# A change to a kernel

A Trainium2 kernel in raw Bass. Each change is traced through the code before it is run; then its result is given, and at the end why.

## The inputs

From the reference program:

~~~python
D_MODEL = 2048
BATCH = 1
SEQ = 256
DEPTH = 1
N_META = 16
SB_HEADS = 8
SB_HEAD_DIM = D_MODEL // 16
SB_WIDTH = SB_HEADS * SB_HEAD_DIM
POOL_WINDOWS = (2, 4, 8, 16)
POOL_GROUPS = len(POOL_WINDOWS)
POOL_WIDTH = D_MODEL // 2
POOL_GROUP_DIM = POOL_WIDTH // POOL_GROUPS
Q_BLOCK = 128
RMS_EPS = 1e-6
IN_SIZES = (SB_WIDTH, SB_WIDTH, SB_WIDTH, SB_WIDTH, POOL_WIDTH, POOL_WIDTH, D_MODEL, D_MODEL)
IN_COLS = sum(IN_SIZES)
CHUNK = 64
RET_HEADS = 8
RET_DK = D_MODEL // 16
RET_DV = D_MODEL // RET_HEADS
GDN_HEADS = 16
GDN_DK = D_MODEL // GDN_HEADS
GDN_DV = D_MODEL // GDN_HEADS
CONV_K = 4
XATTN_HEADS = 4
XATTN_DH = D_MODEL // XATTN_HEADS
MEM_TOKENS = 256
D_FF = 4 * D_MODEL
ROPE_THETA = 10000.0
NORM_EPS = 1e-6
GDN_QKV = 2 * GDN_HEADS * GDN_DK + GDN_HEADS * GDN_DV
IN_SPLITS = (RET_HEADS * RET_DK, RET_HEADS * RET_DK, RET_HEADS * RET_DV, RET_HEADS * RET_DV,
             GDN_QKV, GDN_HEADS, GDN_HEADS, GDN_HEADS * GDN_DV, D_MODEL, D_MODEL)
def setup_inputs(seed=0):
    out = dict(first_inputs(seed))
    for name, value in second_inputs(seed + 1).items():
        if name != "x":
            out[name + "_2"] = value
    return out
def setup_inputs(seed=0):
    import zlib
    import numpy as np
    out = dict(_drawn_inputs(seed))
    spreads = {}
    factors = {'norm_gain': 4.155,
     'norm_mix_g_2': 3.348,
     'ret_gn_g_2': 8.0,
     'gdn_norm_g_2': 8.0,
     'norm_x_g_2': 8.0,
     'norm_mem_g_2': 8.0,
     'norm_ffn_g_2': 13.912,
     'norm_final_g_2': 7.729}
    for name, (base, spread) in spreads.items():
        noise = np.random.default_rng([zlib.crc32(name.encode()), seed]).standard_normal(out[name].shape)
        drawn = base * np.exp(spread * noise) if base else spread * noise
        out[name] = jnp.asarray(drawn.astype(out[name].dtype))
    for name, factor in factors.items():
        out[name] = (out[name] * factor).astype(out[name].dtype)
    return out
~~~

## The kernel

This version passes the check below. Parts that the changes do not touch are left out, as marked.

~~~python
import numpy as np
import concourse.bass as bass
from concourse import mybir
ALU = mybir.AluOpType
ACT = mybir.ActivationFunctionType
F32 = mybir.dt.float32
F32R = mybir.dt.float32r
I32 = mybir.dt.int32
P = P_ = 128
D = 2048
NT = 16
T = 256
META = 16
L = T + META
# ... lines 15 to 18 left out
    def add(tag, i, src, c0, nu=2, r0=0, kt=8, nc=256):
        out.append((tag, i, src, r0, c0, nu, kt, nc))
# ... lines 21 to 78 left out
TURNS = {("u", 0), ("rq", 0), ("mk", 0), ("wo2", 0), ("xq", 0), ("xo", 0), ("f1", (0, 0))}
VEC = {}
for _name, _n in (("norm_gain", 16), ("final_gain", 16), ("norm_mix_g_2", 16), ("norm_x_g_2", 16),
                  ("norm_mem_g_2", 16), ("norm_ffn_g_2", 16), ("norm_final_g_2", 16), ("pool_scale", 8),
                  ("ret_gn_g_2", 16), ("gdn_norm_g_2", 1), ("conv_w_2", 192), ("dt", 16), ("alog", 16)):
    VEC[_name] = (sum(n for _, n in VEC.values()), _n)
# ... lines 85 to 92 stand in the diff
    c = np.zeros((P, NCON), np.float32)
    p = np.arange(P)[:, None]
    f = np.arange(P)[None, :]
    same = (p // 64) == (f // 64)
# ... lines 97 to 103 stand in the diff
    }
    for d in (1, 2, 4, 8, 16, 32):
        r, g = p % 64, f[:, 0:64]
        tab[f"m{d}"] = -1.0 * ((r // (2 * d) == g // (2 * d)) & (g % (2 * d) >= d) & (r % (2 * d) < d))
    for name, v in tab.items():
        o, n = CON[name]
# ... lines 110 to 124 left out
        self.places, self.turn, self.freed, self.held = list(places), 0, {}, set()
    def take(self):
        while True:
            self.turn += 1
            p = self.places[self.turn % len(self.places)]
            if p not in self.held:
                return p, self.freed.get(p)
    def free(self, p, name, value):
        self.held.discard(p)
        self.freed[p] = (name, value)
class Plan:
    def __init__(self):
        self.steps, self.at, self.n = [], {}, {}
    def up(self, name, by=1):
        self.n[name] = self.n.get(name, 0) + by
        return self.n[name]
    def add(self, stage, key, **values):
        self.steps.append((stage, key))
        self.at[stage, key] = values
        return values
RAW, SPL = 3, 3
COLS = [(0, 256, 0), (256, 400, 112), (400, 416, 240)]
def make_plan():
    P = Plan()
    up, add, at = P.up, P.add, P.at
    order = pairs()
    main, side, tmp = Ring([0, 1]), Ring([2, 3, 4, 5]), Ring([0, 1, 2, 3])
    units = [(pi, k, order[pi][6], order[pi][7]) for pi, k in unit_order(order)]
    P.units, P.pairs = units, []
# ... lines 154 to 166 left out
    def lo_to(n):
        while done["lo"] < min(n, 2 * len(units)):
            j, k = divmod(done["lo"], 2)
            done["lo"] += 1
            hi_to(j + 1)
            add("lo", (j, k))
            if k == 1:
                load_to(j + 1 + RAW)
    tasks = []
# ... lines 176 to 179 left out
    def drain():
        while tasks:
            slot()
    waiting = []
    def begin(kind, tag, ready):
        t, idx, src, r0, c0, nu, kt, nc = order[done["pair"]]
        assert t == tag, (t, tag)
        done["pair"] += 1
        bank, freed = main.take()
        P.pairs.append({"kind": kind, "tag": tag, "idx": idx, "nu": nu, "kt": kt, "nc": nc, "bank": bank, "freed": freed, "ready": ready})
        return P.pairs[-1]
    def unit(half=False, hooks={}, lazy=False, first=None, last=None):
# ... lines 192 to 214 left out
    def pair(kind, tag, ready, evac, half=False, lazy=False, hooks={}, defer=False):
        p = begin(kind, tag, ready)
        full = done["unit"] + p["nu"]
        def read():
            name, value = evac(tag, p["idx"], p["bank"], full)
            main.free(p["bank"], name, value)
        for k in range(p["nu"]):
            end = k == p["nu"] - 1
            unit(half, hooks, lazy and end, read_late if k == 0 else None, (lambda: waiting.append(read)) if end and defer else read if end else None)
    def turns(kind, two, ready, half=False, hooks={}):
        ps = [(begin(kind, tag, ready), evac) for tag, evac in two]
        full = done["unit"] + 3
        def read(n):
            def f():
                p, evac = ps[n]
                name, value = evac(p["tag"], p["idx"], p["bank"], full + n)
                main.free(p["bank"], name, value)
            return f
        for k in range(4):
            unit(half, hooks, first=read_late if k == 0 else None, last=read(k - 2) if k > 1 else None)
    def evac(stage, idx, b, full, by="ev", **more):
        s = 0 if stage in ("u", "k", "v", "gab", "res", "rv", "rg", "gta", "gz", "gtb") else up("sum")
        return add(stage, idx, b=b, full=full, sum=s, ev=up(by), **more)
    def emptied(r):
        return ("sum", r["sum"]) if r["sum"] else ("ev", r["ev"])
# ... lines 240 to 287 left out
    P.sum0 = up("nrm_vec")
    add("fold0", 0)
    b, f = side.take()
    add("r0s", 0, b=b, bf=f, full=up("nrm_pe"))
    lo_to(8)
# ... lines 293 to 309 stand in the diff
    for j in range(2, 4):
        pair("W", "u", phase1, ev_u, hooks=hooks)
    def ev_gp(tag, j, bs, full):
        t, f = tmp.take()
        r = evac("gp", j, bs, full, t=t, tf=f, sig=up("sig"), g=up("gated"))
        tmp.free(t, "gated", r["g"])
        return emptied(r)
    for j in range(4):
        pair("T", "gp", phase1, ev_gp)
    def g_mix():
        for g in range(4):
            b, bf = side.take()
            t, tf = tmp.take()
# ... lines 323 to 327 left out
    def ev_plain(stage):
        def f(tag, j, bs, full):
            return emptied(evac(stage, j, bs, full))
        return f
# ... lines 332 to 347 left out
    drain()
# ... lines 349 to 351 left out
    def g_att(h):
        b, bf = side.take()
# ... lines 354 to 360 left out
        b, bf = side.take()
        r = add("att_o", h, b=b, bf=bf, full=up("att_pe"), o=up("att_out"))
        side.free(b, "att_out", r["o"])
# ... lines 364 to 369 stand in the diff
                h += 1
            slots += 1
            for x in list(live):
# ... lines 373 to 379 stand in the diff
        def f(tag, j, bs, full):
            t, tf = tmp.take()
            gate[0] = t
            return emptied(evac(stage, j, bs, full, t=t, tf=tf, sig=up("sig")))
        return f
    def ev_pu(tag, j, bs, full):
# ... lines 386 to 392 left out
    drain()
    P.pu_end = done["unit"]
    def ev_ga(tag, j, bs, full):
        t, tf = tmp.take()
# ... lines 397 to 418 left out
    P.layer1 = P.n["a_lo"]
    phase2 = ("a_lo", [at["a2", k // 2]["lo"] for k in range(NT)])
    late = []
    def nrm(name, k, first, twice=False):
        t, tf = tmp.take() if not first else (None, None)
# ... lines 424 to 434 left out
    P.xlast = {}
    def ev_res(stage, names):
        def f(tag, idx, bs, full):
            j = idx[1] if isinstance(idx, tuple) else idx
            r = evac("res", (stage, idx), bs, full, j=j, before=P.xlast.get(j))
            P.xlast[j] = r["ev"]
            if names:
                late.append(j)
                if 1 < len(late) and j < 7:
                    nrm_add(names, late.pop(0))
            return emptied(r)
# ... lines 446 to 448 left out
    def finish(name, by="row"):
        b, bf = side.take()
# ... lines 451 to 461 left out
        def f():
            for k in keys:
                add(stage, k, used=last, res=res, hi=up("a_hi"), lo=up("a_lo"))
        return {(last, 0): f}
    def hooks_for(j, stage, res, keys, nu=2):
# ... lines 467 to 482 left out
    def second_half(stage, res, keys, then=None):
        keys, used = list(keys), done["unit"]
        def f(part):
            def g():
                for k in keys[part::2]:
                    add(stage, k, used=used, **res, hi=up("a_hi"), lo=up("a_lo"))
                if then and not part:
                    then()
            return g
        return {(used, 1): f(0), (used + 1, 0): f(1)}
    phase3 = ("a_lo", Ready("a3", 1))
    hooks3 = second_half("a3", {"res": "wo"}, range(8, NT), lambda: flush(("n1", "n2")))
# ... lines 495 to 499 left out
        P.mixed = up("nrm_vec")
# ... lines 501 to 503 left out
        b, bf = side.take()
        r = add("mixf", 0, b=b, bf=bf, full=up("nrm_pe"), a=up("nrm_act", 2), r=up("nrm_vec", 4))
        side.free(b, "nrm_vec", r["r"] - 3)
        P.mix_ready = r["r"]
        yield
        finish("tok", "token")
        P.tok_ready = at["fin", "tok"]["r"]
# ... lines 511 to 517 left out
    P.xn = {}
    tasks.append(g_factors())
    def g_gab(t):
        yield
        b, bf = side.take()
# ... lines 523 to 527 left out
        b, bf = side.take()
        r = add("gab2", 0, b=b, bf=bf, full=up("gab_pe"), a=up("gab_act", 3), v=up("gab_vec"))
        side.free(b, "gab_act", r["a"] - 1)
        yield
    def ev_token_gate(stage, then):
        def f(tag, h, bs, full):
# ... lines 534 to 561 stand in the diff
        for e in range(2):
            b, bf = side.take()
            r = add("rsc", (h, e), b=b, bf=bf, full=up("ret_pe"), v=up("ret_vec"))
            side.free(b, "ret_vec", r["v"])
# ... lines 566 to 573 left out
        side.free(b1, "ret_vec", r["v"])
        normed.add(h)
        yield
    normed = set()
    def g_rtr(h):
        while h not in normed:
# ... lines 580 to 585 stand in the diff
            side.free(b, "ret_m", r["m"])
# ... lines 587 to 596 stand in the diff
    def ev_gab(tag, j, bs, full):
        t, tf = tmp.take()
        r = evac("gab", j, bs, full, t=t, tf=tf)
        tmp.held.add(t)
        tasks.append(g_gab(t))
        return emptied(r)
    pair("G", "gab", phase3, ev_gab, half=True)
    P.cacc, P.used = None, {}
    def ev_conv(n):
        def f(tag, h, bs, full):
            if h == 0 and n == 0:
                add("begin_gdn", 0)
            r = evac("conv", (h, n), bs, full)
            tasks.append(g_conv(n, h))
            return emptied(r)
        return f
    def g_conv(n, h):
# ... lines 614 to 616 left out
        t, tf = tmp.take()
# ... lines 618 to 631 left out
        b, bf = side.take()
        r = add("cvn", (h, n), t=t, b=b, bf=bf, full=up("cnv_pe"), a=up("cnv_act", 2))
        side.free(b, "cnv_act", r["a"] - 1)
        P.cacc = ("cnv_pe", r["full"])
# ... lines 636 to 647 left out
    def g_gdn(h):
        b1, f1 = side.take()
        b2, f2 = side.take()
# ... lines 651 to 664 left out
        b2, f2 = side.take()
# ... lines 666 to 671 left out
        for d in (2, 4, 8, 16, 32):
# ... lines 673 to 680 left out
            b2, f2 = side.take()
# ... lines 682 to 693 left out
        for ch in range(4):
# ... lines 695 to 702 left out
            b2, f2 = side.take() if ch < 3 else (None, None)
            assert ch or not h or h - 1 in ended
            r = add("g_o", (h, ch), b1=b1, f1=f1, b2=b2, f2=f2, p=up("gdn_pe"), ps=up("gdn_pe") if ch < 3 else 0,
                    s=up("gdn_vec", 2) if ch < 3 else 0, o=up("gdn_vec"))
            if ch < 3:
                side.free(b2, "gdn_vec", r["s"])
            side.free(b1, "gdn_vec", r["o"])
# ... lines 710 to 717 stand in the diff
        add("g_end", h, v=up("gdn_vec", 4))
        yield
# ... lines 720 to 754 left out
    def ev_act(stage):
        def f(tag, j, bs, full):
            return "eva", add(stage, j, b=bs, full=full, ev=up("eva", 4))["ev"]
        return f
# ... lines 759 to 765 stand in the diff
    phase5 = ("a_lo", Ready("a4", 2))
    ev_wo2 = ev_res("wo2", ("n3",))
    turns("T", (("wo2", ev_wo2), ("wo2", ev_wo2)), phase5, hooks=hooks5)
    for j in range(2, 8):
        pair("T", "wo2", phase5, ev_wo2, lazy=j == 7, hooks=hooks_for(j == 7, "a5", "wo2", range(8)))
# ... lines 771 to 787 left out
        b, bf = side.take()
# ... lines 789 to 793 left out
        b, bf = side.take()
# ... lines 795 to 808 left out
    P.xq_end = done["unit"]
# ... lines 810 to 816 left out
    P.xo_end = done["unit"]
# ... lines 818 to 820 left out
    P.b_end = None
# ... lines 822 to 841 left out
    def ev_f1(tag, i, bs, full):
        t, tf = tmp.take()
# ... lines 844 to 856 left out
        P.b_end = done["unit"]
    add("fin5", 0, s=up("nrm_vec"), a=up("nrm_act", 2), r=up("nrm_vec", 4))
    for i in range(4):
        for by, key in (("act", (i // 2, i % 2)), ("vec", (2 + i // 2, i % 2))):
# ... lines 861 to 863 left out
def program(nc, A):
    P = make_plan()
    at, units = P.at, P.units
    sems = {}
    def S(name):
        if name not in sems:
            sems[name] = nc.alloc_semaphore("s_" + name)
        return sems[name]
# ... lines 872 to 874 left out
    def place(off, shape, dt=F32, name=None):
        made[0] += 1
        return nc.alloc_sbuf_tensor_at(name or f"t{made[0]}", shape, dt, offset=off)
# ... lines 878 to 896 left out
    con_off = ar.off
    con = ar.get([P_, NCON], F32, "con")
    vec = ar.get([P_, NVEC], F32, "vec")
    tmps, tmps_r = [], []
# ... lines 901 to 916 left out
    r0 = ar.get([P_, L], name="r0")
# ... lines 918 to 941 left out
    cosb = ar.get([P_, T], name="cosb")
    sinb = ar.get([P_, T], name="sinb")
    dec = ar.get([P_, 8, 384], name="dec")
    ret_at = ar.off
    rqk = [[ar.get([P_, 2, T], name=f"rqk{2 * i + n}") for n in range(2)] for i in range(2)]
    rr = [ar.get([P_, 2, T], name=f"rr{i}") for i in range(2)]
    rv = [ar.get([P_, 2, 512], name=f"rv{i}") for i in range(2)]
    Gt = [ar.get([P_, 2, 512], name=f"Gt{i}") for i in range(2)]
# ... lines 950 to 961 left out
    ang = ar.get([P_, T], name="ang")
# ... lines 963 to 971 left out
    def block(where, name, shape=(P_, 4, 128)):
# ... lines 973 to 980 left out
    gz = [block(vpos, "gz_0", (P_, 512))]
# ... lines 982 to 991 left out
    gz.append(ar.get([P_, 512], name="gz_1"))
    osum = ar.get([P_, 4], name="osum")
    ors = ar.get([P_, 4], name="ors")
    elast = [ar.get([P_, 4, 2], name=f"elast{i}") for i in range(2)]
    mrow = ar.get([P_, T], name="mrow")
# ... lines 997 to 1003 stand in the diff
    ar = Arena(rest_at)
    ar.get([P_, 1024])
# ... lines 1006 to 1024 left out
    bank = {i: nc.alloc_psum_tensor(f"bank{i}", [P_, 512], F32) for i in range(2, 6)}
    def C(name):
        o, n = CON[name]
        return con[:, o:o + n]
    def V(name, i, n=1):
        o = VEC[name][0]
        return vec[:, o + i:o + i + n]
    def two(x):
        return x.rearrange("p (a b) -> p a b", a=2)
    def flat(x):
        return x.rearrange("p a b -> p (a b)")
    def f2(x):
        return x[:, :, :].rearrange("p a b -> p (a b)")
# ... lines 1038 to 1060 left out
    s2 = sinb[:, :].unsqueeze(1).broadcast_to([P_, 2, T])
# ... lines 1062 to 1068 left out
    def tensor_program(q):
        asked = {}
        def free(f):
            if f:
                q.wait_ge(S(f[0]), f[1])
        def ones_sum(r, src, n):
            q.matmul(bank[r["b"]][:, 0:n], C("ones"), src, start=True, stop=True, skip_group_check=True).then_inc(S("nrm_pe"), 1)
        def mm_group(out, lhsT, rhs, start=True, stop=True):
            return q.matmul(out, lhsT, rhs, start=start, stop=stop, skip_group_check=True)
# ... lines 1078 to 1089 left out
        def mm(key):
            j, half = key
# ... lines 1092 to 1188 left out
        def s_mixf(_, r):
# ... lines 1190 to 1192 left out
        def s_gab1(_, r):
            free(r["bf"])
            q.wait_ge(S("ev"), at["gab", 0]["ev"])
            for k in range(2):
                ins = transpose(bank[r["b"]][:, 32 * k:32 * (k + 1)], tmps[r["t"]][0:32, k * 128:(k + 1) * 128], C("ident")[0:32, 0:32])
            ins.then_inc(S("gab_pe"), 1)
        def s_gab2(_, r):
            free(r["bf"])
            q.wait_ge(S("gab_vec"), at["gab1", 0]["v"])
            for k in range(2):
# ... lines 1203 to 1213 stand in the diff
            q.wait_ge(S("ret_vec"), at["rope", (h, 1)]["v"])
            mm_group(bank[r["b"]][:, 0:256], rr[1][:, e, 0:128], rr[0][:, e, :])
            mm_group(bank[r["b"]][:, 256:384], rr[1][:, e, 128:256], rr[0][:, e, 128:256]).then_inc(S("ret_pe"), 1)
        def s_rav(h, r):
# ... lines 1218 to 1220 left out
            q.wait_ge(S("ret_vec"), at["rsc", (h, 1)]["v"])
# ... lines 1222 to 1227 left out
            ins.then_inc(S("ret_pe"), 1)
        def s_rtr(key, r):
            h, e = key
            free(r["bf"])
            q.wait_ge(S("ret_vec"), at["rgt", h]["v"])
# ... lines 1233 to 1235 left out
            ins.then_inc(S("ret_pe"), 1)
        def s_cvn(key, r):
            free(r["bf"])
            q.wait_ge(S("ones_r"), 1)
            q.wait_ge(S("cnv_act"), at["cvq", key]["a"])
            mm_group(bank[r["b"]][:, :], ones_r[:, :], cacc_r[:, :], start=True, stop=False)
            q.wait_ge(S("cnv_vec"), at["cvl", key]["lo"])
            mm_group(bank[r["b"]][:, :], ones_r[:, :], tmps_r[r["t"]][:, :], start=False, stop=True).then_inc(S("cnv_pe"), 1)
# ... lines 1244 to 1246 left out
        def s_g_dec(h, r):
# ... lines 1248 to 1250 left out
            q.wait_ge(S("gab_vec"), at["gab1", 0]["v"])
# ... lines 1252 to 1265 left out
        def s_g_inv0(h, r):
# ... lines 1267 to 1275 left out
        def s_g_up(key, r):
# ... lines 1277 to 1287 left out
        def s_g_down(key, r):
# ... lines 1289 to 1339 left out
        def s_g_tr(h, r):
            free(r["bf"])
            q.wait_ge(S("gdn_vec"), at["g_end", h]["v"])
# ... lines 1343 to 1377 left out
        def s_xt(key, r):
            g, m = key
            free(r["bf"])
            q.wait_ge(S("ev"), P.xlast[2 * g + 1])
            for i in range(4):
# ... lines 1383 to 1389 stand in the diff
        q.wait_ge(S("warm"), 1)
        for _ in range(6):
            mm_group(bank[2][:, 0:256], tmps[0][:, 0:128], tmps[0][:, 0:256])
        for stage, key in P.steps:
# ... lines 1394 to 1397 left out
    def scalar_program(q):
        def free(f):
            if f:
                q.wait_ge(S(f[0]), f[1])
# ... lines 1402 to 1420 left out
        def s_a1(k, r):
# ... lines 1422 to 1427 left out
            q.activation(Ahi[:, k * L:(k + 1) * L], hs[:, k, :], ACT.Copy, scale=V("norm_gain", k)).then_inc(S("a_hi"), 1)
        def s_sq0(j, r):
# ... lines 1430 to 1432 left out
            q.activation(dst[:, :], flat(hs[:, 2 * j:2 * j + 2, :]), ACT.Square).then_inc(S("nrm_act"), 1)
        def rsqrt(out, in_, scale, eps, name, value):
            q.activation(out, in_, ACT.Ln, scale=scale, bias=eps).then_inc(S(name), 1)
            q.wait_ge(S(name), value - 1)
            q.activation(out, out, ACT.Exp, scale=-0.5).then_inc(S(name), 1)
# ... lines 1438 to 1482 left out
        def s_nrm(key, r):
# ... lines 1484 to 1501 left out
            if name == "n2":
                for m in range(2):
                    q.activation(dst[:, m * T:(m + 1) * T], src[:, m * T:(m + 1) * T], ACT.Square,
                                 scale=V("final_gain", 2 * k + m)).then_inc(S("nrm_act"), 1)
            else:
                q.activation(dst[:, :], src, ACT.Square).then_inc(S("nrm_act"), 1)
# ... lines 1508 to 1516 left out
        def s_mixf(_, r):
            q.wait_ge(S("nrm_pe"), r["full"])
            rsqrt(rs2, bank[r["b"]][:, 0:T], 1.0 / D, C("eps12"), "nrm_act", r["a"])
        def gained(stage, scale):
            def f(k, r):
                if stage == "a3":
                    q.wait_ge(S("nrm_vec"), at["begin2", 0]["g12"])
                q.wait_ge(S("w_used"), r["used"])
                q.wait_ge(S("ev"), at["res", (r["res"], k // 2)]["ev"])
                q.activation(Ahi[:, k * T:(k + 1) * T], X[:, k, :], ACT.Copy, scale=scale(k)).then_inc(S("a_hi"), 1)
            return f
# ... lines 1528 to 1534 stand in the diff
            q.activation(beta[:, :, :], b[:, :, 16:32], ACT.Sigmoid).then_inc(S("gab_act"), 1)
            q.activation(gtm2[:, :, :], gtm[:, :, :], ACT.Abs).then_inc(S("gab_act"), 1)
            q.wait_ge(S("gab_act"), r["a"] - 3)
            q.activation(gtm2[:, :, :], gtm2[:, :, :], ACT.Exp, scale=-1.0).then_inc(S("gab_act"), 1)
            q.wait_ge(S("gab_act"), r["a"] - 2)
            q.activation(gtm2[:, :, :], gtm2[:, :, :], ACT.Ln, bias=1.0).then_inc(S("gab_act"), 1)
            q.activation(ea[:, :], V("alog", 0, 16), ACT.Exp).then_inc(S("gab_act"), 1)
        def s_gab2(_, r):
# ... lines 1543 to 1548 left out
        def token_sigmoid(gate):
            def f(h, r):
                for m in range(2):
                    t = tmps[r["t"][m]][:, :]
                    if gate:
                        free(r["tf"][m])
                    q.wait_ge(S("ev"), r["ev"])
                    q.activation(t, gate(h, m) if gate else t, ACT.Sigmoid).then_inc(S("sig"), 1)
            return f
        def s_rtr(key, r):
            h, e = key
            q.wait_ge(S("ret_pe"), r["full"])
            for d in range(2):
                k = 4 * h + 2 * e + d
                q.activation(Macc2[:, k, :], bank[r["b"]][:, d * T:(d + 1) * T], ACT.Copy, scale=V("ret_gn_g_2", k)).then_inc(S("ret_m"), 1)
        def s_rav(h, r):
            q.wait_ge(S("ret_vec"), r["v"])
            rsqrt(rsd[:, :], mv[:, :, 1], 1.0, C("eps5"), "ret_act", r["a"])
        def s_begin_gdn(_, r):
            q.wait_ge(S("ret_m"), RET_END)
            q.activation(ones_r[:, :], C("ones"), ACT.Copy).then_inc(S("ones_r"), 1)
        def s_cvs(key, r):
            free(r["tf"])
            q.wait_ge(S("cnv_vec"), at["cv1", key]["v"])
            q.activation(tmps[r["t"]][:, :], f2(cacc), ACT.Sigmoid).then_inc(S("cnv_act"), 1)
        def s_cvq(key, r):
            q.wait_ge(S("cnv_vec"), r["z"])
            s = tmps[r["t"]][:, :]
            q.activation(s, f2(qkv[key[1]]), ACT.Square).then_inc(S("cnv_act"), 1)
            q.wait_ge(S("cnv_act"), r["a"] - 1)
            q.activation(cacc_r[:, :], s, ACT.Copy).then_inc(S("cnv_act"), 1)
        def s_cvn(key, r):
            q.wait_ge(S("cnv_pe"), r["full"])
            rsqrt(tmps[r["t"]][:, :], bank[r["b"]][:, :], 1.0, C("eps6"), "cnv_act", r["a"])
        def s_g_dec(h, r):
            if h:
                q.wait_ge(S("gdn_vec"), at["g_up", (h - 1, 4)]["v"])
                q.wait_ge(S("gdn_act"), at["g_dec", h - 1]["el"])
            q.wait_ge(S("gdn_pe"), r["p1"])
            q.activation(f2(ecr), bank[r["b1"]][:, :], ACT.Exp).then_inc(S("gdn_act"), 1)
            if h >= 2:
                q.wait_ge(S("gdn_vec"), at["g_o", (h - 2, 2)]["s"])
            q.wait_ge(S("gdn_act"), r["e"])
            q.activation(elast[h % 2][:, :, :], ecr[:, :, 63:128:64], ACT.Copy).then_inc(S("gdn_act"), 1)
            q.wait_ge(S("gdn_vec"), r["a3"])
            q.activation(f2(dM), f2(dM), ACT.Exp).then_inc(S("gdn_act"), 1)
            q.activation(f2(dU), f2(dU), ACT.Exp, scale=-1.0).then_inc(S("gdn_act"), 1)
        def onto_diagonal(s):
            for x in HALF:
                q.activation(TT_[s][x, :, x], Tc[x, :, :], ACT.Copy).then_inc(S("gdn_act"), 1)
        def s_g_inv0(h, r):
# ... lines 1600 to 1605 left out
        def s_g_up(key, r):
            q.wait_ge(S("gdn_pe"), r["p3"])
            q.activation(f2(Tn), bank[r["b3"]][:, :], ACT.Copy).then_inc(S("gdn_act"), 1)
        def s_g_down(key, r):
            q.wait_ge(S("gdn_vec"), r["x"])
            onto_diagonal(key[0] % 2)
        def s_g_w(h, r):
            q.wait_ge(S("gdn_pe"), r["p"])
            q.activation(f2(Mn[h % 2]), bank[r["b"]][:, :], ACT.Copy, scale=-1.0).then_inc(S("gdn_act"), 1)
        def s_g_nrm(h, r):
            free(r["tf"])
            q.wait_ge(S("gdn_vec"), at["g_o", (h, 3)]["o"])
            if h:
                q.wait_ge(S("gdn_vec"), at["g_end", h - 1]["v"])
            for k in range(4):
# ... lines 1621 to 1628 stand in the diff
            q.activation(Ahi[:, k * T:(k + 1) * T], mblk[k // 2][:, k % 2 * T:(k % 2 + 1) * T], ACT.Copy,
                         scale=V("norm_mem_g_2", k)).then_inc(S("a_hi"), 1)
        def s_mv(j, r):
# ... lines 1632 to 1634 left out
            else:
                q.wait_ge(S("gdn_vec"), at["g_end", 7]["v"])
                q.wait_ge(S("gdn_pe"), at["g_w", 7]["p"])
            d = double[r["b"]]
            for n in range(2):
                for m in range(2):
                    o = m * 512 + n * 256
                    q.activation(vpc[2 * j + n][:, m, :], d[:, o:o + 256], ACT.Copy, scale=fmem[:, m:m + 1]).then_inc(S("eva"), 1)
# ... lines 1643 to 1672 left out
        def s_fsq(j, r):
            for m in range(2):
                free(r["tf"][m])
                q.wait_ge(S("fadd"), r["x"] - 1 + m)
                q.activation(tmps[r["t"][m]][:, :], XT2(j, m), ACT.Square, accum_out=ss[:, m, j:j + 1]).then_inc(S("fsq"), 1)
        def s_fin5(_, r):
            q.wait_ge(S("nrm_vec"), r["s"])
            rsqrt(rs5[:, :], ssum[:, :], 1.0 / D, C("eps6"), "nrm_act", r["a"])
        def s_out(key, r):
            if r["by"] == "act":
                q.wait_ge(S("nrm_vec"), at["fin5", 0]["r"])
                q.wait_ge(S("fxg"), at["fxg", key[0]]["g"])
                q.activation(XT2(*key), XT2(*key), ACT.Copy, scale=rs5[:, key[1]:key[1] + 1]).then_inc(S("out_act"), 1)
# ... lines 1686 to 1694 stand in the diff
        q.wait_ge(S("warm"), 1)
        q.activation(tmps[1][:, 0:1], tmps[0][:, 0:1], ACT.Copy)
        for stage, key in P.steps:
            if stage in own:
                own[stage](key, at.get((stage, key)))
    def vector_program(q):
        own_step, own_res = [0], [0]
        def tt(out, a, b, o):
            return q.tensor_tensor(out, a, b, o)
# ... lines 1704 to 1707 left out
        def free(f):
            if f:
                q.wait_ge(S(f[0]), f[1])
        def full(r):
            q.wait_ge(S("w_used"), r["full"])
# ... lines 1713 to 1729 left out
        def s_a1(k, r):
            q.wait_ge(S("a_hi"), r["hi"])
            c = slice(k * L, (k + 1) * L)
            stt(Alo[:, c], hs[:, k, :], V("norm_gain", k), Ahi[:, c].bitcast(F32), ALU.mult, ALU.subtract).then_inc(S("a_lo"), 1)
        def s_sq0(j, r):
# ... lines 1735 to 1738 left out
            q.wait_ge(S("nrm_act"), r["sq"])
# ... lines 1740 to 1744 left out
            q.tensor_scalar(w, v_, scale, eps, ALU.mult, ALU.add).then_inc(S("nrm_vec"), 1)
# ... lines 1746 to 1833 left out
            def f(_, r):
                free(r["tf"])
                full(r)
                x = two(tmps[r["t"]][:, :])
                summed(x, r)
                tt(x, x, scale, ALU.mult).then_inc(S("ev"), 1)
# ... lines 1840 to 1869 left out
            def f(j, r):
                q.wait_ge(S("a_hi"), r["hi"])
                tt(A2(Alo, j), src(j), A2(Ahi, j).bitcast(F32), ALU.subtract).then_inc(S("a_lo"), 1)
            return f
        def gained_low(gain):
            def f(k, r):
                q.wait_ge(S("a_hi"), r["hi"])
                c = slice(k * T, (k + 1) * T)
                stt(Alo[:, c], X[:, k, :], gain(k), Ahi[:, c].bitcast(F32), ALU.mult, ALU.subtract).then_inc(S("a_lo"), 1)
# ... lines 1879 to 1919 left out
        def s_mixf(_, r):
# ... lines 1921 to 1927 left out
        def s_trig(n, r):
# ... lines 1929 to 1951 left out
            else:
                q.wait_ge(S("trig_act"), 1)
# ... lines 1954 to 1960 left out
        def s_gab(_, r):
# ... lines 1962 to 1965 left out
            q.reduce_sum(tmps[r["t"]][0:32, 0:T], both, mybir.AxisListType.X).then_inc(S("gab_sum"), 1)
            q.wait_ge(S("gab_sum"), 1)
            tt(tmps[r["t"]][0:32, 0:T], tmps[r["t"]][0:32, 0:T], rs2[0:32, :], ALU.mult).then_inc(S("ev"), 1)
        def s_gab1(_, r):
# ... lines 1970 to 1978 left out
        def s_gab2(_, r):
            q.wait_ge(S("gab_act"), r["a"])
            tt(bg[:, :, :], bg[:, :, :], beta[:, :, :], ALU.mult).then_inc(S("gab_vec"), 1)
        def ev_rqk(n):
            def f(h, r):
                if h == 0:
                    q.wait_ge(S("trig_act"), 2)
# ... lines 1986 to 1991 stand in the diff
                stt(x, x, 1.0 if n == 0 else float(128 ** -0.5), rb2, ALU.mult, ALU.mult).then_inc(S("ev"), 1)
            return f
        def s_rv(h, r):
            q.wait_ge(S("nrm_vec"), P.tok_ready)
            if h >= 2:
                q.wait_ge(S("ret_pe"), at["rav", h - 2]["full"])
# ... lines 1998 to 2005 left out
        def gate_on(gate, last, stage):
            def f(h, r):
                if last:
# ... lines 2009 to 2015 stand in the diff
            return Gt[h % 2][:, m, :]
        def gdn_gate(h, m):
            return gz[m][:, :]
        def s_rg(h, r):
            if h >= 2:
                q.wait_ge(S("ret_vec"), at["rgt", h - 2]["v"])
            full(r)
            by_token(lambda m: ret_gate(h, m), r)
        def s_token_gate(h, r):
# ... lines 2025 to 2027 left out
            by_token(lambda m: tmps[r["t"][m]][:, :], r)
        def s_rgt(h, r):
            q.wait_ge(S("gated"), at["gta_in", h]["g"])
            q.wait_ge(S("ret_vec"), at["rn", h]["v"])
            for k in range(4):
                y, c = yn[:, k, :], slice(k // 2 * 256, (k // 2 + 1) * 256)
# ... lines 2034 to 2044 stand in the diff
        def s_rsc(key, r):
            h, e = key
# ... lines 2047 to 2049 left out
            q.wait_ge(S("ret_pe"), r["full"])
            tt(ST[:, e, :], bank[r["b"]][:, 0:384], dec[:, 2 * h + e, :], ALU.mult).then_inc(S("ret_vec"), 1)
        def s_rav(h, r):
            if h:
                q.wait_ge(S("ret_vec"), at["rn", h - 1]["v"])
            q.wait_ge(S("ret_pe"), r["full"])
            for k in range(4):
                q.bn_stats(st6[:, k, :], bank[r["b"][k // 2]][:, k % 2 * 256:(k % 2 + 1) * 256]).then_inc(S("ret_vec"), 1)
            for k in range(4):
                q.wait_ge(S("ret_vec"), r["v"] - 7 + k)
                q.bn_aggr(mv[:, k, :], st6[:, k, :]).then_inc(S("ret_vec"), 1)
        def s_rn(h, r):
            if h:
                q.wait_ge(S("ret_pe"), at["rtr", (h - 1, 1)]["full"])
            else:
                q.wait_ge(S("nrm_vec"), at["fin", "n1"]["r"])
            q.wait_ge(S("ret_act"), at["rav", h]["a"])
            for k in range(4):
                q.tensor_scalar(yn[:, k, :], bank[r["b"][k // 2]][:, k % 2 * 256:(k % 2 + 1) * 256], mv[:, k, 0:1], rsd[:, k:k + 1],
                                ALU.subtract, ALU.mult).then_inc(S("ret_vec"), 1)
        def s_begin_gdn(_, r):
# ... lines 2071 to 2099 left out
        def s_cvq(key, r):
# ... lines 2101 to 2119 left out
        def s_g_dec(h, r):
# ... lines 2121 to 2142 left out
        def s_g_inv0(h, r):
# ... lines 2144 to 2146 left out
            for x in HALF:
                tt(Cm[x, :, :], bk(r["b1"])[x, :, x], bc("m1")[x, :, :], ALU.mult).then_inc(S("gdn_vec"), 1)
            q.wait_ge(S("gdn_vec"), r["c"])
            tt(Tc[:, :, :], Cm[:, :, :], bc("eye"), ALU.add).then_inc(S("gdn_vec"), 1)
            q.wait_ge(S("gab_vec"), at["gab2", 0]["v"])
# ... lines 2152 to 2154 left out
        def s_g_up(key, r):
# ... lines 2156 to 2162 left out
            if d == 4:
                tt(f2(qg[s]), f2(qkv[0]), f2(ecr), ALU.mult).then_inc(S("gdn_vec"), 1)
        def s_g_down(key, r):
# ... lines 2166 to 2174 left out
        def s_g_o(key, r):
            h, ch = key
            s, t_ = h % 2, ch // 2
            if ch < 3:
                q.wait_ge(S("gdn_act"), at["g_dec", h]["el"])
# ... lines 2180 to 2185 left out
                        q.tensor_copy(S_[:, g, :], src).then_inc(S("gdn_vec"), 1)
                    else:
                        stt(S_[:, g, :], S_[:, g, :], elast[s][:, 2 * g + t_, ch % 2:ch % 2 + 1], src, ALU.mult, ALU.add).then_inc(S("gdn_vec"), 1)
            if h and ch == 0:
                q.wait_ge(S("gdn_pe"), at["g_tr", h - 1]["p"])
            q.wait_ge(S("gdn_pe"), r["p"])
# ... lines 2192 to 2198 stand in the diff
                c = h % 2 * 256 + k % 2 * 128
                stt(o, o, ors[:, k:k + 1], gz[k // 2][:, c:c + 128], ALU.mult, ALU.mult).then_inc(S("gdn_vec"), 1)
        def s_g_tr(h, r):
            q.wait_ge(S("gdn_pe"), r["p"])
            m = flat(Macc2[:, 2 * h:2 * h + 2, :])
            stt(m, bank[r["b"]][:, :], V("gdn_norm_g_2", 0), m, ALU.mult, ALU.add).then_inc(S("gdn_m"), 1)
        def s_diag(_, r):
            free(r["tf"])
            q.wait_ge(S("nrm_vec"), at["fin", "mem"]["r"])
            for k in range(2):
                ts1(tmps[r["t"]][:, k * 128:(k + 1) * 128], C("ident"), fmem[:, k:k + 1], ALU.mult).then_inc(S("nrm_vec"), 1)
# ... lines 2210 to 2265 left out
        def s_f2(i, r):
            b, j = i
            if b:
                q.wait_ge(S("fadd"), at["f2", (b - 1, j)]["ev"])
# ... lines 2270 to 2279 left out
        def s_fin5(_, r):
            q.wait_ge(S("fsq"), P.n["fsq"])
            q.reduce_sum(ssum[:, :], ss[:, :, :], mybir.AxisListType.X).then_inc(S("nrm_vec"), 1)
            q.wait_ge(S("nrm_act"), r["a"])
# ... lines 2284 to 2293 left out
        own = {"lo": s_lo, "lo0": s_lo0, "a1": s_a1, "sq0": s_sq0, "fold0": s_fold0, "r0": s_r0, "u": s_u, "gp": s_gp, "mix": s_mix, "q": s_q,
# ... lines 2295 to 2307 left out
               "x_t": s_x_t, "x_o": s_x_o, "f1": s_f1, "f2": s_f2, "fxg": s_fxg, "fin5": s_fin5, "out": s_out}
        for stage, key in P.steps:
            if stage in own:
                own[stage](key, at.get((stage, key)))
    def gpsimd_program(q):
        def causal(buf):
# ... lines 2314 to 2319 stand in the diff
            if stage == "pad_k":
                q.wait_ge(S("a_lo"), NT)
                q.wait_ge(S("nrm_vec"), at["r0", 0]["r"])
                q.memset(kT[:, 8 * L:8 * L + 112], 0.0).then_inc(S("pad"), 1)
            elif stage == "pad_v":
# ... lines 2325 to 2329 left out
            elif stage == "att_e":
                q.wait_ge(S("att_act"), r["a"])
                causal(ab[key % 2])
            elif stage == "begin2":
                q.wait_ge(S("a_lo"), P.layer1)
# ... lines 2335 to 2340 stand in the diff
                for z in TT_:
                    q.memset(z[:, :, :], 0.0).then_inc(S("zeroed"), 1)
# ... lines 2343 to 2374 left out
        for stage, key in P.steps:
# ... lines 2376 to 2399 left out
def layout(inputs):
# ... lines 2401 to 2403 left out
    for n, (pi, k) in enumerate(unit_order(order)):
        tag, idx, src, r0, c0, nu, kt, ncol = order[pi]
# ... lines 2406 to 2436 left out
~~~

## The check

Each version is built for the chip and then run in the instruction-level simulator with its race detector on. The run must end, and the outputs must be finite and agree with the reference within bounds. A version can fail by a data race, a semaphore race, a deadlock, NaN or inf, wrong values, a read of memory that it has not written, or a refusal by the build. The simulator fills memory that was never written with NaN and refuses most reads of bytes that still belong to an earlier tile. The race detector takes semaphore waits and drains, with what follows from them, as order. Queue order serves between TensorE's matmuls and transposes, except in the row-tile case below; on another engine it does not order a compute instruction's write after an earlier compute instruction's read, whatever the distance. It also counts as data races, when nothing orders them, two engines on one PSUM bank and 32-partition quadrant, reads included; two matmuls from different row tiles of one tiling mode into one bank and quadrant; and two Pool instructions in which different Q7 cores both read or both write the same 16 partitions, the cores being counted from each operand's start partition. A wait on an engine's compute instruction covers its earlier compute instructions. Most reads of SBUF or PSUM bytes last written under another tensor's name are refused, padding included.

## Change 1, to the kernel above

~~~diff
--- before.py
+++ after.py
@@ -85,8 +85,8 @@
 NVEC = sum(n for _, n in VEC.values())
 CON = {}
 for _name, _n in (("ident", 128), ("ones", 128), ("nones", 128), ("ntri", 128), ("ltc", 128), ("su", 128),
-                  ("strict", 128), ("rot", 128), ("eye", 64), ("m1", 64), ("m2", 64), ("m4", 64), ("m8", 64),
-                  ("m16", 64), ("m32", 64), ("invf", 1), ("eps6", 1), ("eps5", 1), ("eps12", 1)):
+                  ("strict", 128), ("room", 128), ("eye", 64), ("m1", 64), ("m2", 64), ("m4", 64), ("m8", 64),
+                  ("m16", 64), ("m32", 64), ("invf", 1), ("eps6", 1), ("eps5", 1), ("eps12", 1), ("sgn", 1), ("mhalf", 4)):
     CON[_name] = (sum(n for _, n in CON.values()), _n)
 NCON = sum(n for _, n in CON.values())
 def constants():
@@ -97,7 +97,7 @@
     tab = {
         "ident": p == f, "ones": np.ones((P, P)), "nones": -np.ones((P, P)), "ntri": -1.0 * (p >= f),
         "ltc": (p <= f) & same, "su": (p > f) & same, "strict": (f < p) & same,
-        "eye": p % 64 == f[:, 0:64], "rot": 1.0 * (p == f - 64) - 1.0 * (p == f + 64),
+        "eye": p % 64 == f[:, 0:64], "room": np.zeros((P, P)), "mhalf": np.full((P, 4), -0.5), "sgn": np.where(np.arange(P) < 64, -1.0, 1.0)[:, None],
         "invf": (1.0 / (np.float32(10000.0) ** (np.arange(0, 128, 2, dtype=np.float32) / np.float32(128))))[
             np.arange(P) % 64][:, None],
         "eps6": np.full((P, 1), 1e-6), "eps5": np.full((P, 1), 1e-5), "eps12": np.full((P, 1), 1e-12),
@@ -293,17 +293,18 @@
     add("mm", (3, 1))
     add("ucopy", 0, b=first[0], full=3, c=up("ucopy"))
     main.free(first[0], "ucopy", 1)
+    lo_to(10)
+    r = at["r0s", 0]
+    add("r0", 0, b=r["b"], full=r["full"], a=up("nrm_act", 2), r=up("nrm_vec", 4))
+    side.free(r["b"], "nrm_vec", at["r0", 0]["r"] - 3)
     def first_rows():
-        r = at["r0s", 0]
-        add("r0", 0, b=r["b"], full=r["full"], a=up("nrm_act", 2), r=up("nrm_vec", 4))
-        side.free(r["b"], "nrm_vec", at["r0", 0]["r"] - 3)
         evac("u", 0, first[0], 3, pool=up("pooled"))
     def second_read():
         name, value = emptied(evac("u", 1, first[1], 4, pool=up("pooled")))
         main.free(first[1], name, value)
     def load_rest():
         add("load_rest", 0)
-    hooks = {(4, 0): first_rows, (5, 1): second_read, (6, 0): load_rest}
+    hooks = {(4, 0): first_rows, (4, 1): second_read, (6, 0): load_rest}
     def ev_u(tag, j, bs, full):
         r = evac("u", j, bs, full, pool=up("pooled"))
         return emptied(r)
@@ -364,6 +365,8 @@
         yield
     def g_heads():
         live, h, slots = [], 0, 0
+        yield
+        yield
         while h < 8 or live:
             if h < 8 and slots % 2 == 0:
                 live.append(g_att(h))
@@ -373,7 +376,6 @@
                 if next(x, "end") == "end":
                     live.remove(x)
             yield
-    drain()
     tasks.append(g_heads())
     gate = {}
     def ev_gate(stage):
@@ -534,28 +536,36 @@
             a, b = tmp.take(), tmp.take()
             ts = (a[0], b[0])
             tmp.held.update(ts)
-            r = evac(stage, h, bs, full, t=ts, tf=(a[1], b[1]), sig=up("sig", 2))
-            tasks.append(g_gate(stage, h, ts, then))
+            r = evac(stage, h, bs, full, t=ts, tf=(a[1], b[1]))
+            tasks.append(g_gate(stage, h, r, then))
             return emptied(r)
         return f
-    def g_gate(stage, h, ts, then):
+    def g_gate(stage, h, r, then):
+        ts = r["t"]
+        add(stage + "_sig", h, t=ts, tf=r["tf"], ev=r["ev"], sig=up("sig", 2))
         yield
         r = add(stage + "_in", h, t=ts, g=up("gated", 2))
         tmp.free(ts[0], "gated", r["g"] - 1)
         tmp.free(ts[1], "gated", r["g"])
-        yield
         if then:
             tasks.append(then(h))
+        yield
+    def ev_rqk(n):
+        def f(tag, h, bs, full):
+            r = evac(tag, h, bs, full)
+            t, tf = tmp.take()
+            tmp.held.add(t)
+            add("rshift", (h, n), t=t, tf=tf, s=32 * (h + 1))
+            return emptied(r)
+        return f
     def ev_rv(tag, h, bs, full):
         tasks.append(g_ret(h))
         return emptied(evac("rv", h, bs, full))
     def g_ret(h):
         for n in range(2):
-            b, bf = side.take()
-            t, tf = tmp.take()
-            r = add("rope", (h, n), b=b, bf=bf, t=t, tf=tf, full=up("ret_pe"), v=up("ret_vec", 3))
-            side.free(b, "ret_vec", r["v"] - 2)
-            tmp.free(t, "ret_vec", r["v"])
+            m = at["rshift", (h, n)]
+            r = add("rope", (h, n), t=m["t"], s=m["s"], v=up("ret_vec", 3))
+            tmp.free(m["t"], "ret_vec", r["v"])
         yield
         while NT // 2 - 1 not in P.xn:
             yield
@@ -580,6 +590,8 @@
             yield
         add("rgt", h, v=up("ret_vec", 4))
         yield
+        if h == 3:
+            yield
         for e in range(2):
             b, bf = side.take()
             r = add("rtr", (h, e), b=b, bf=bf, full=up("ret_pe"), m=up("ret_m", 2))
@@ -587,10 +599,10 @@
             yield
     for h in range(4):
         if h == 0:
-            turns("T", (("rq", ev_plain("rq")), ("rk", ev_plain("rk"))), phase3, half=True, hooks=hooks3)
+            turns("T", (("rq", ev_rqk(0)), ("rk", ev_rqk(1))), phase3, half=True, hooks=hooks3)
         else:
-            pair("T", "rq", phase3, ev_plain("rq"))
-            pair("T", "rk", phase3, ev_plain("rk"))
+            pair("T", "rq", phase3, ev_rqk(0))
+            pair("T", "rk", phase3, ev_rqk(1))
         pair("N", "rv", phase3, ev_rv)
         pair("N", "rg", phase3, ev_token_gate("rg", None))
         pair("N", "gta", phase3, ev_token_gate("gta", g_rtr))
@@ -710,8 +722,8 @@
             if ch < 3:
                 yield
         t, tf = tmp.take()
-        r = add("g_nrm", h, t=t, tf=tf, a=up("gdn_act", 6))
-        tmp.free(t, "gdn_act", r["a"] - 2)
+        r = add("g_nrm", h, t=t, tf=tf, a=up("gdn_act", 4), p=up("gdn_pool", 2))
+        tmp.free(t, "gdn_act", r["a"])
         yield
         while h // 2 not in gates:
             yield
@@ -759,7 +771,6 @@
     turns("T", (("mk", ev_plain("mk")), ("mk", ev_plain("mk"))), phase4, half=True, hooks=hooks4)
     for j in range(2, 8):
         pair("T", "mk", phase4, ev_plain("mk"), half=True)
-    drain()
     for j in range(4):
         pair("N", "mv", phase4, ev_act("mv"), hooks=hooks_for(j == 3, "a4", None, range(6), 4))
     hooks5 = second_half("a4", {}, range(6, 8))
@@ -997,7 +1008,7 @@
     vn = place(A_off + 4 * NT * T, [P_, 2, 128], name="vn")
     S_ = place(A_off + 4 * NT * L + 4 * NT * T, [P_, 2, 128], name="state")
     cacc_r = place(kpos[1], [P_, 512], F32R, name="cacc_r")
-    ones_r = place(con_off + 4 * CON["rot"][0], [P_, P_], F32R, name="ones_r")
+    ones_r = place(con_off + 4 * CON["room"][0], [P_, P_], F32R, name="ones_r")
     mblk = [place(kpos[n], [P_, 512], name=f"mblk{n}") for n in (0, 1, 5, 6, 3, 4, 2, 7)]
     kpc = mblk
     vpc = [place(o, [P_, 2, 256], name=f"vpc{n}") for n, o in enumerate(vpos)]
@@ -1203,11 +1214,6 @@
                 mm_group(bank[r["b"]][:, k * 16:(k + 1) * 16], C("ltc"), la[:, k, :])
                 ins = mm_group(bank[r["b"]][:, 32 + k * 16:32 + (k + 1) * 16], C("su"), la[:, k, :])
             ins.then_inc(S("gab_pe"), 1)
-        def s_rope(key, r):
-            h, n = key
-            free(r["bf"])
-            q.wait_ge(S("ev"), at[("rq", "rk")[n], h]["ev"])
-            mm_group(bank[r["b"]][:, :], C("rot"), f2(rqk[h % 2][n])).then_inc(S("ret_pe"), 1)
         def s_rsc(key, r):
             h, e = key
             free(r["bf"])
@@ -1383,7 +1389,7 @@
                 ins = transpose(bank[r["b"]][:, i * 128:(i + 1) * 128], X[:, 4 * g + i, m * 128:(m + 1) * 128])
             ins.then_inc(S("xt_pe"), 1)
         own = {"xt": s_xt, "r0s": s_r0s, "mix": s_mix, "vtr": s_vtr, "att_z": s_att_z, "att_e": s_att_e, "att_o": s_att_o, "fin": s_fin,
-               "mixf": s_mixf, "gab1": s_gab1, "gab2": s_gab2, "rope": s_rope, "rsc": s_rsc, "rav": s_rav, "rtr": s_rtr,
+               "mixf": s_mixf, "gab1": s_gab1, "gab2": s_gab2, "rsc": s_rsc, "rav": s_rav, "rtr": s_rtr,
                "cvn": s_cvn, "g_dec": s_g_dec, "g_mat": s_g_mat, "g_inv0": s_g_inv0, "g_up": s_g_up, "g_down": s_g_down,
                "g_vb": s_g_vb, "g_w": s_g_w, "g_v": s_g_v, "g_o": s_g_o, "g_tr": s_g_tr, "rmem": s_rmem, "x_s": s_x_s,
                "x_t": s_x_t, "x_o": s_x_o}
@@ -1528,7 +1534,10 @@
         def s_trig(n, r):
             if n:
                 q.wait_ge(S("trig_vec"), r["v"])
-                q.activation((sinb if n == 1 else cosb)[:, :], ang[:, :], ACT.Sin).then_inc(S("trig_act"), 1)
+                if n == 1:
+                    q.activation(sinb[:, :], ang[:, :], ACT.Sin, scale=C("sgn")).then_inc(S("trig_act"), 1)
+                else:
+                    q.activation(cosb[:, :], ang[:, :], ACT.Sin).then_inc(S("trig_act"), 1)
         def s_gab1(_, r):
             b = bank[r["b"]][:, 0:64].rearrange("p (t c) -> p t c", t=2)
             q.wait_ge(S("gab_vec"), r["v"] - 2)
@@ -1621,8 +1630,6 @@
                 c = slice(k % 2 * 128, (k % 2 + 1) * 128)
                 q.activation(tmps[r["t"]][:, k * 128:(k + 1) * 128], ob[:, k // 2, c], ACT.Square,
                              accum_out=osum[:, k:k + 1]).then_inc(S("gdn_act"), 1)
-            q.wait_ge(S("gdn_act"), r["a"] - 2)
-            rsqrt(ors[:, :], osum[:, :], 1.0 / 128, C("eps6"), "gdn_act", r["a"])
         def s_memn(k, r):
             q.wait_ge(S(f"mb{k // 2}"), 16)
             q.wait_ge(S("w_used"), r["used"])
@@ -1686,9 +1693,9 @@
         own = {"xt": s_xt, "tables": s_tables, "fsq": s_fsq, "fin5": s_fin5, "out": s_out, "hi": s_hi, "hi0": s_hi0, "ucopy": s_ucopy, "load_vec": s_load_vec, "a1": s_a1, "sq0": s_sq0, "r0": s_r0, "gp": s_gp, "mix": s_mix, "att_z": s_att_z, "att_e": s_att_e,
                "mp": sigmoid_in_place, "ma": sigmoid_in_place, "ga": s_ga, "a2": s_a2, "nrm": s_nrm, "fin": s_fin, "mixf": s_mixf,
                "a3": gained("a3", lambda k: g12[:, k:k + 1]), "a5": gained("a5", lambda k: V("norm_x_g_2", k)),
-               "a7": gained("a7", lambda k: V("norm_ffn_g_2", k)), "trig": s_trig, "gab1": s_gab1, "gab2": s_gab2, "rg": token_sigmoid(lambda h, m: Gt[h % 2][:, m, :]),
-               "gta": token_sigmoid(None), "rtr": s_rtr, "rav": s_rav, "begin_gdn": s_begin_gdn, "cvs": s_cvs, "cvq": s_cvq, "cvn": s_cvn,
-               "gz": token_sigmoid(lambda h, m: gz[m][:, :]), "gtb": token_sigmoid(None), "g_dec": s_g_dec, "g_inv0": s_g_inv0, "g_up": s_g_up, "g_down": s_g_down,
+               "a7": gained("a7", lambda k: V("norm_ffn_g_2", k)), "trig": s_trig, "gab1": s_gab1, "gab2": s_gab2, "rg_sig": token_sigmoid(lambda h, m: Gt[h % 2][:, m, :]),
+               "gta_sig": token_sigmoid(None), "rtr": s_rtr, "rav": s_rav, "begin_gdn": s_begin_gdn, "cvs": s_cvs, "cvq": s_cvq, "cvn": s_cvn,
+               "gz_sig": token_sigmoid(lambda h, m: gz[m][:, :]), "gtb_sig": token_sigmoid(None), "g_dec": s_g_dec, "g_inv0": s_g_inv0, "g_up": s_g_up, "g_down": s_g_down,
                "g_w": s_g_w, "g_nrm": s_g_nrm, "memn": s_memn, "mv": s_mv, "a4": s_a4, "x_s": s_x_s,
                "a6": s_a6, "f1": s_f1}
         q.dma_start(vec[:, 0:16], A["vec"][:, 0:16]).then_inc(S("ld_gain"), 16)
@@ -1986,6 +1993,7 @@
                     q.wait_ge(S("nrm_vec"), P.mix_ready)
                 elif h >= 2:
                     q.wait_ge(S("ret_vec"), at["rope", (h - 2, n)]["v"])
+                    q.wait_ge(S(f"rshift{n}"), at["rshift", (h - 2, n)]["s"])
                 full(r)
                 x = rqk[h % 2][n][:, :, :]
                 summed(x, r)
@@ -2009,7 +2017,7 @@
                     q.wait_ge(S("gated"), at[last, h]["g"])
                 for m in range(2):
                     g = gate(h, m)
-                    q.wait_ge(S("sig"), at[stage, h]["sig"] - 1 + m)
+                    q.wait_ge(S("sig"), at[stage + "_sig", h]["sig"] - 1 + m)
                     tt(g, g, tmps[r["t"][m]][:, :], ALU.mult).then_inc(S("gated"), 1)
             return f
         def ret_gate(h, m):
@@ -2034,11 +2042,11 @@
                 tt(y, y, Gt[h % 2][:, k % 2, c], ALU.mult).then_inc(S("ret_vec"), 1)
         def s_rope(key, r):
             h, n = key
-            free(r["tf"])
-            q.wait_ge(S("ev"), at[("rq", "rk")[n], h]["ev"])
-            q.wait_ge(S("ret_pe"), r["full"])
             x3 = two(tmps[r["t"]][:, :])
-            tt(x3, two(bank[r["b"]][:, :]), s2, ALU.mult).then_inc(S("ret_vec"), 1)
+            q.wait_ge(S(f"rshift{n}"), r["s"])
+            if h:
+                q.wait_ge(S("ret_pe"), at["rsc", (h - 1, 1)]["full"])
+            tt(x3, x3, s2, ALU.mult).then_inc(S("ret_vec"), 1)
             tt(rr[n][:, :, :], rqk[h % 2][n][:, :, :], c2, ALU.mult).then_inc(S("ret_vec"), 1)
             q.wait_ge(S("ret_vec"), r["v"] - 1)
             tt(rr[n][:, :, :], rr[n][:, :, :], x3, ALU.add).then_inc(S("ret_vec"), 1)
@@ -2192,7 +2200,7 @@
             rows = slice(64 * (ch % 2), 64 * (ch % 2) + 64)
             q.tensor_copy(ob[rows, t_, :], bank[r["b1"]][rows, 0:256]).then_inc(S("gdn_vec"), 1)
         def s_g_end(h, r):
-            q.wait_ge(S("gdn_act"), at["g_nrm", h]["a"])
+            q.wait_ge(S("gdn_pool"), at["g_nrm", h]["p"])
             q.wait_ge(S("gated"), at["gtb_in", h // 2]["g"])
             for k in range(4):
                 o = ob[:, k // 2, k % 2 * 128:(k % 2 + 1) * 128]
@@ -2314,6 +2322,9 @@
             for lo, n, b0 in ((0, 128, META), (256, 128, 0), (400, 16, 0)):
                 q.affine_select(out=buf[:, lo:lo + n], in_=buf[:, lo:lo + n], compare_op=ALU.is_gt, fill=0.0, base=b0,
                                 pattern=[[1, n]], channel_multiplier=-1).then_inc(S("att_pool"), 1)
+        def free(f):
+            if f:
+                q.wait_ge(S(f[0]), f[1])
         q.memset(tmps[0][:, 0:256], 0.0).then_inc(S("warm"), 1)
         for stage, key in P.steps:
             r = at.get((stage, key))
@@ -2335,6 +2346,22 @@
                 q.dma_start(pi32[:, :], A["pos"]).then_inc(S("ld_pos"), 16)
                 q.dma_start(f2(dec), A["dec"]).then_inc(S("ld_dec"), 16)
                 q.dma_start(Mm[:, :, :], A["memT"]).then_inc(S("ld_mem"), 16)
+            elif stage == "rshift":
+                h, n = key
+                free(r["tf"])
+                q.wait_ge(S("ev"), at[("rq", "rk")[n], h]["ev"])
+                x, y = f2(rqk[h % 2][n]), tmps[r["t"]]
+                if h:
+                    q.wait_ge(S("ret_vec"), at["rope", (h - 1, n)]["v"])
+                q.dma_start(y[0:64, :], x[64:128, :]).then_inc(S(f"rshift{n}"), 16)
+                q.dma_start(y[64:128, :], x[0:64, :]).then_inc(S(f"rshift{n}"), 16)
+            elif stage == "g_nrm":
+                q.wait_ge(S("gdn_act"), r["a"])
+                if key:
+                    q.wait_ge(S("gdn_vec"), at["g_end", key - 1]["v"])
+                q.tensor_scalar(ors[:, :], osum[:, :], 1.0 / 128, 1e-6, ALU.mult, ALU.add).then_inc(S("gdn_pool"), 1)
+                q.wait_ge(S("gdn_pool"), r["p"] - 1)
+                q.tensor_tensor(ors[:, :], ors[:, :], C("mhalf"), ALU.pow).then_inc(S("gdn_pool"), 1)
             elif stage == "begin_gdn":
                 q.wait_ge(S("ret_m"), RET_END)
                 q.memset(cst[:, :, 0:3], 0.0).then_inc(S("zeroed"), 1)
~~~

### Trace

1. Inventory, in diff order.
 - CON: "rot" becomes "room" (zeros, still 128 columns); "sgn" (1) and "mhalf" (4) join the end.
 - Planning of "r0" moves ahead of the hooks, after `lo_to(10)`; the second u read moves from hook (5,1) to (4,1).
 - Two yields are added in `g_heads`, and its preceding `drain()` is removed.
 - Sigmoids become "_sig" steps planned in `g_gate`; `then` is appended before the last yield.
 - `ev_rqk` plans "rshift" (held tmp slot, semaphores rshift0/1). "rope" loses its side bank and its `ret_pe` increment.
 - `g_rtr(3)` yields once more.
 - `g_nrm`: `gdn_act` 6 becomes 4, and `gdn_pool` 2 is new.
 - The `drain()` before "mv" is removed.
 - `ones_r` sits over "room"; the tensor `s_rope` is deleted; Sin takes scale `C("sgn")`; the ACT rsqrt of `ors` is deleted.
 - Vector: `ev_rqk`, `gate_on`, `s_rope` and `s_g_end` waits change. Pool: rshift and g_nrm bodies are added.

2. Constants. The two new names are last, so every earlier offset holds. Growth is 5 columns, 20 bytes per partition. `ones_r` has offset `CON["room"][0]`, the old rot offset, and 128 F32R columns fit it exactly. No printed code reads `C("rot")` or `C("room")`, and ones_r is written whole by `s_begin_gdn` under its own name. Closed.

3. Rotation sign. The old matmul gives out[m] = sum over p of rot[p,m]·x[p]: for m<64 that is -x[m+64], for m>=64 it is +x[m-64]. The new copies give y[0:64]=x[64:128] and y[64:128]=x[0:64]. sinb is now sin(sgn·ang), so rows 0-63 are -sin. Row 5: old -x[69]·sin; new x[69]·(-sin). Row 70: x[6]·sin both ways. cosb keeps no scale. The Trainium skill's ScalarE page allows a [128,1] per-partition scale, applied before the function. Sine being odd, the range of the argument is kept if symmetric. The only printed reader of sinb is `s2`. Closed.

4. The move of r0. `nrm_vec` and `nrm_act` are raised at the new place, so the numbers follow plan order. PE "r0s" is planned before `lo_to(8)`, and mm(3,1) before r0, so Vector reaches r0 with its PE producer already ahead. `lo_to(10)` covers unit 4; with SPL=3 it reuses slot 1, last used by unit 1, planned earlier. Is the second u read too early at (4,1)? It carries full=4, units 0 to 3, whose lo values end at 8, planned before. `main.free(first[1])` now precedes the next pair's `begin` by more. No cycle.

5. rshift, head 0. Vector raises `ev` after writing rqk[0][n]; Pool waits that `ev` and the slot's `tf`, then issues two DMAs of 64 partitions, each +16. s=32·(0+1)=32 is both in full. Rope waits rshift{n}>=32 before reading the slot.
 Head 1: could its early engine completions fill the count of head 0, the hazard the Trainium skill's DMA page warns of? Pool first waits `at["rope", (h - 1, n)]["v"]`, and rope(0,n) waited 32. So head 1's increments start only from 32. Head 3: starts after rope(2,n), which waited 96; target 128. No foreign increment can meet a wait.

6. WAR on rqk. Head 2 rewrites rqk[0][n]. Its evacuation waits rope(0,n) and rshift{n}>=32, so Vector's and the DMA's reads are both finished. Slot release is ("ret_vec", v), the last add that reads x3. For n=0 and n=1 the semaphores are distinct. Closed.

7. Rope's neighbours. The old `ret_pe` wait also ordered rr against the previous head's PE reads, as the rope matmul followed them. The new line `q.wait_ge(S("ret_pe"), at["rsc", (h - 1, 1)]["full"])` supplies that; rsc(h-1,0) precedes it on PE. Three ops count v-2, v-1, v; `wait v - 1` covers both products before the add. `rsc` waits rope(h,1).v, which covers rope(h,0). c2 and s2 are ready since `ev_rqk` at h=0 waited trig_act 2 on the same engine. Closed.

8. Pool queue cycle? rshift(h) waits rope(h-1,n). rope(h-1) is planned in the first step of `g_ret(h-1)`, appended at rv(h-1); the rg and gta pairs come between that and rq(h). Unless tasks starve across those slots, rope is earlier in the plan. Should it be later, Vector would still run rq(h), then rope(h-1), whose own inputs come from rshift(h-1), already ahead on Pool. No cycle in either order.

9. Ring tmp, 4 slots. rq and rk hold two; rg needs two more, with `take` spinning if all four are held and giving one slot twice if three are. Rope frees both when `g_ret` first runs, before or around rg's evacuation. gta(h-1)'s two are freed in the second step of its `g_gate`. The rv pair and the rg units give slots for `g_ret`. `slot` is left out, so this remains a residual risk.

10. "_sig" split. `sig` is raised when the step is added, and ACT runs in that same plan order. The step carries t, tf, ev, so `free(r["tf"][m])` and the `ev` wait work. `gate_on` reads `stage + "_sig"`, value -1+m. The "_in" step follows in the same generator, so the key exists and precedes it. Slots remain held until "_in". All four ACT keys are renamed. Closed for the printed readers.

11. g_nrm. Four Squares give `gdn_act` 4, with a their end; the tmp slot is released at a. Pool waits a, then g_end(h-1).v for the WAR on ors. The pow waits p-1 after the tensor_scalar, so its in-place read is ordered. g_end waits p, which carries ACT's reads of ob. The next head's writes to osum: ACT waits g_end(h-1).v, which includes Pool's read of osum. The eps term keeps the base positive; (mean+1e-6)^-0.5 equals the former Exp(-0.5·Ln). All operands are [P,4] in SBUF, so the no-PSUM rule for GpSimd holds. Con's load reaches Pool through `gdn_act`, as ACT has long used con. The Trainium skill does not say whether `pow` is available to GpSimd tensor_tensor; a small refusal risk.

12. Removed drain before g_heads. The heads may now begin beside tasks left at that point. An earlier `drain()` stays after the ev_plain section, and two yields are added before the first `g_att`. Which tasks lie between is left out, so this cannot be settled.

13. Removed drain before mv. `s_mv` on ACT has a branch waiting g_end 7. If g_end(7), and with it g_nrm(7), were planned after that mv, ACT would wait for Vector, Vector for gdn_pool, Pool for ACT's g_nrm(7) later in the queue: a cycle. Does the plan put it before? The mk phase gives a turns group of 4 units and six more pairs, each with task slots, and mv 0 has its own units before its evacuation. The printed branch also exempts some j. The tail looks likely to end in time, but the count depends on left-out lines.

14. Weighing. No certain fault was found. First in rank of what remains is a deadlock from step 13 or step 12, then the ring of step 9, then the legality of pow. The riskiest new access is the rshift DMA pair into a tmp slot. It is closed by `q.wait_ge(S(f"rshift{n}"), r["s"])` with the Pool wait on rope(h-1,n). The forecast is a pass, with deadlock as the main alternative.

Verdict before the run: it passes the check (chance of passing: 69 in 100).

### Result

The version passed the check. It also gave the right result on a Trainium2 chip.

## Why change 1 passed

A near version failed with a semaphore race:

~~~text
SemaphoreRace: DVE (I-23355) waits for semaphore $195 s_rshift >= 32, which can be met by Pool (I-27407) (incremented it to 16), Pool (I-27408) (incremented it to 32) and also by Pool (I-27411) (incremented it to 48), Pool (I-27412) (incremented it to 64): on hardware the wait may pass after either.
~~~

From that version to this one:

~~~diff
--- before.py
+++ after.py
@@ -548,7 +548,7 @@
         tmp.free(ts[0], "gated", r["g"] - 1)
         tmp.free(ts[1], "gated", r["g"])
-        yield
         if then:
             tasks.append(then(h))
+        yield
     def ev_rqk(n):
         def f(tag, h, bs, full):
@@ -556,5 +556,5 @@
             t, tf = tmp.take()
             tmp.held.add(t)
-            add("rshift", (h, n), t=t, tf=tf, s=up("rshift", 32))
+            add("rshift", (h, n), t=t, tf=tf, s=32 * (h + 1))
             return emptied(r)
         return f
@@ -592,5 +592,4 @@
         yield
         if h == 3:
-            yield
             yield
         for e in range(2):
@@ -1995,5 +1994,5 @@
                 elif h >= 2:
                     q.wait_ge(S("ret_vec"), at["rope", (h - 2, n)]["v"])
-                    q.wait_ge(S("rshift"), at["rshift", (h - 2, n)]["s"])
+                    q.wait_ge(S(f"rshift{n}"), at["rshift", (h - 2, n)]["s"])
                 full(r)
                 x = rqk[h % 2][n][:, :, :]
@@ -2045,5 +2044,5 @@
             h, n = key
             x3 = two(tmps[r["t"]][:, :])
-            q.wait_ge(S("rshift"), r["s"])
+            q.wait_ge(S(f"rshift{n}"), r["s"])
             if h:
                 q.wait_ge(S("ret_pe"), at["rsc", (h - 1, 1)]["full"])
@@ -2353,6 +2352,8 @@
                 q.wait_ge(S("ev"), at[("rq", "rk")[n], h]["ev"])
                 x, y = f2(rqk[h % 2][n]), tmps[r["t"]]
-                q.dma_start(y[0:64, :], x[64:128, :]).then_inc(S("rshift"), 16)
-                q.dma_start(y[64:128, :], x[0:64, :]).then_inc(S("rshift"), 16)
+                if h:
+                    q.wait_ge(S("ret_vec"), at["rope", (h - 1, n)]["v"])
+                q.dma_start(y[0:64, :], x[64:128, :]).then_inc(S(f"rshift{n}"), 16)
+                q.dma_start(y[64:128, :], x[0:64, :]).then_inc(S(f"rshift{n}"), 16)
             elif stage == "g_nrm":
                 q.wait_ge(S("gdn_act"), r["a"])
~~~

The easiest place to break was the pair of Pool copies into the rope slot. In the near version every head and both n counted on one semaphore, `up("rshift", 32)`, and Pool issued the n = 1 copies without waiting for the n = 0 ones. The message says a DVE wait for 32 could be met by the increments to 16 and 32, or also by those to 48 and 64. That is likely rope (0, 0) waiting while the copies of (0, 1) are in flight. The DMA page of the Trainium skill gives the same rule: in-flight transfers sharing a semaphore can fill each other's count before the data has landed.

Here `S(f"rshift{n}")` separates the two n, and `s=32 * (h + 1)` counts per n: 32, 64, 96, 128. Within one n, Pool waits `at["rope", (h - 1, n)]["v"]` before new copies. That rope has waited for the full previous count, so no later increment can meet an earlier wait. The two copies of one rshift may share the semaphore because only their sum is awaited. Whether separate semaphores alone would suffice was not run; where rope (h - 1, n) stands before rq or rk of head h on Vector, the `ev` wait already orders it.

The trace in hindsight. The forecast was right. Step 5 decided it: it found both the per-n semaphore and the Pool wait on the previous rope, with targets 32 and 128 recounted correctly. Steps 9, 12 and 13 rested on left-out lines about the task slots. The pass settles them for this plan: no tmp slot is given twice with harm, and neither removed `drain()` makes a cycle. It also settles that `ALU.pow` in a Pool `tensor_tensor` is accepted and gives right values, on the chip too, which step 11 had left open.

To carry over. When a compute shuffle is replaced by DMAs that several consumers wait on, check that every transfer able to raise a semaphore is issued only after each wait on an earlier value has passed, or after the increments that this wait counts have landed, and give concurrent streams separate semaphores.
